# A change to a kernel

A Trainium2 kernel in Tile. Each change is traced through the code before it is run; then its result is given, and at the end why.

## The inputs

From the reference program:

~~~python
D_MODEL = 1024
BATCH = 1
SEQ = 512
DEPTH = 2
DEC_BATCH = 1
DEC_SEQ = 32
PAST_LEN = 1024
CHUNK = 64
N_A_LAYERS = DEPTH // 2
N_B_LAYERS = DEPTH - N_A_LAYERS
PLE_DIM = 256
D_FF = 2816
NORM_EPS = 1e-6
SSM_EXPAND = 2
D_INNER = SSM_EXPAND * D_MODEL
SSM_HEAD_DIM = 64
SSM_HEADS = D_INNER // SSM_HEAD_DIM
SSM_GROUPS = 4
SSM_HEADS_PER_GROUP = SSM_HEADS // SSM_GROUPS
D_STATE = 128
CONV_W = 4
CONV_DIM = D_INNER + 2 * SSM_GROUPS * D_STATE
IN_DIM = D_INNER + CONV_DIM + SSM_HEADS
SSD_CHUNK = CHUNK
SB_HEAD_DIM = 64
SB_HEADS = D_MODEL // SB_HEAD_DIM
SB_KV_HEADS = 4
SB_Q_PER_KV = SB_HEADS // SB_KV_HEADS
Q_BLOCK = 128
kernel_name = "yoco_mamba2_stickbreak_stream_step"
~~~

The reference program's inputs, by name, type and shape:

~~~text
x_prompt: float32 [1, 512, 1024]
x_sample: float32 [1, 32, 1024]
p_prompt: float32 [2, 1, 512, 256]
p_sample: float32 [2, 1, 32, 256]
state_ssm: float32 [1, 1, 32, 64, 128]
state_conv: float32 [1, 1, 3, 3072]
cache_k: float32 [1, 1024, 4, 64]
cache_v: float32 [1, 1024, 4, 64]
ffn_norm: float32 [2, 2, 1024]
ffn_w_gate: float32 [2, 2, 1024, 2816]
ffn_w_up: float32 [2, 2, 1024, 2816]
ffn_w_down: float32 [2, 2, 2816, 1024]
mix_norm: float32 [2, 1024]
ssm_w_in: float32 [1, 1024, 5152]
ssm_conv_w: float32 [1, 4, 3072]
ssm_conv_b: float32 [1, 3072]
ssm_dt_bias: float32 [1, 32]
ssm_a_log: float32 [1, 32]
ssm_d: float32 [1, 32]
ssm_norm: float32 [1, 2048]
ssm_w_out: float32 [1, 2048, 1024]
kv_norm: float32 [1024]
w_k: float32 [1024, 256]
w_v: float32 [1024, 256]
sb_w_q: float32 [1, 1024, 1024]
sb_w_o: float32 [1, 1024, 1024]
ple_norm: float32 [2, 1024]
ple_w_gate: float32 [2, 1024, 1024]
ple_w_proj: float32 [2, 256, 1024]
final_norm: float32 [1024]
~~~

## The kernel

This version passes the check below. Parts that the changes do not touch are left out, as marked.

~~~python
import concourse.bass as bass
import concourse.tile as tile
from concourse import mybir
F32 = mybir.dt.float32
F32R = mybir.dt.float32r
BF16 = mybir.dt.bfloat16
AF = mybir.ActivationFunctionType
ALU = mybir.AluOpType
P = 128
D = 1024
KC = D // P
TP = 512
TS = 32
T = TP + TS
H = T // 2
FF = 2816
NF = FF // P
GROUPS = ((0, 8), (8, 16), (16, 22))
NG = 4
NCH = 4
W = 547
SOFF = 515
PAST = 1024
EPS = 1e-6
BIG = -1.0e30
SP = 5
NORMS = {"f00": 0, "f01": 1, "f10": 2, "f11": 3, "m0": 4, "m1": 5, "kv": 6, "p0": 7, "p1": 8, "fin": 9}
def _body(tc, io):
    nc = tc.nc
    V, S, G, TE = nc.vector, nc.scalar, nc.gpsimd, nc.tensor
    from contextlib import ExitStack
    with ExitStack() as ctx:
        const = ctx.enter_context(tc.tile_pool(name="const", bufs=1))
        pool = ctx.enter_context(tc.tile_pool(name="pool", bufs=1))
        def halves(ap):
            return ap.rearrange("p (a b) -> p a b", a=2)
        xg = {}
        def open_xg():
            xg["st"] = ExitStack()
            xg["pool"] = xg["st"].enter_context(tc.tile_pool(name="xg", bufs=1, side="right", reuse_waits="tile"))
        open_xg()
        ctx.callback(lambda: xg["st"].close())
        gains = const.tile([P, 10, KC], F32, name="gains")
        nc.sync.dma_start(gains, io["gains"])
        x = [pool.tile([P, T], F32, tag=f"x{c}", name=f"x{c}") for c in range(KC)]
        vecs = const.tile([P, 24 * 4 + 24 + 16 + 16 + 2], F32, name="vecs")
# ... lines 47 to 53 left out
        hist = const.tile([P, 24, 3], F32, name="hist")
        nc.scalar.dma_start(hist, io["hist"])
        ones = const.tile([P, P], F32, name="ones")
        V.memset(ones, 1.0)
        epsb = const.tile([P, 1], F32, name="epsb")
        V.memset(epsb, EPS)
        ident = const.tile([P, P], F32, name="ident")
        G.affine_select(out=ident, in_=ones, compare_op=ALU.is_equal, fill=0.0, base=0, pattern=[[-1, P]], channel_multiplier=1)
        upper = const.tile([P, P], F32, name="upper")
        G.affine_select(out=upper, in_=ones, compare_op=ALU.is_ge, fill=0.0, base=0, pattern=[[1, P]], channel_multiplier=-1)
        identb = const.tile([P, P], BF16, name="identb")
        V.tensor_copy(identb, ident)
        def fetch_w(ap, n):
            raw = pool.tile([P, 1024], F32, tag="wraw", name="wraw", bufs=2)
            nc.sync.dma_start(raw[:, :n], ap)
            return raw
        def load_w(ap, n, eng=None, raw=None):
            if raw is None:
                raw = fetch_w(ap, n)
            hi = pool.tile([P, 1024], F32R, tag="whi", name="whi", bufs=2)
            S.activation(hi[:, :n], raw[:, :n], AF.Copy)
            lo = pool.tile([P, 1024], F32R, tag="wlo", name="wlo", bufs=2)
            (eng or V).tensor_tensor(out=lo[:, :n], in0=raw[:, :n], in1=hi[:, :n].bitcast(F32), op=ALU.subtract)
            return hi, lo
        def product(ps, wgt, xs, first=True, last=True, off=0):
            hi, lo = wgt
            n = len(xs)
            for k, (xh, xl) in enumerate(xs):
                wh = hi[:, off + k * P:off + (k + 1) * P]
                wl = lo[:, off + k * P:off + (k + 1) * P]
                steps = ((wh, xh), (wh, xl), (wl, xh))
                for j, (w, v) in enumerate(steps):
                    for a in range(2):
                        TE.matmul(ps[:, a, :H], w, v[:, a * H:(a + 1) * H],
                                  start=first and k == 0 and j == 0, stop=last and k == n - 1 and j == 2)
        def split(dst_hi, dst_lo, src):
            S.activation(dst_hi, src, AF.Copy)
            V.tensor_tensor(out=dst_lo, in0=src, in1=dst_hi.bitcast(F32), op=ALU.subtract)
# ... lines 92 to 96 left out
        class Norm:
            def __init__(self, name, ring=None, share=None):
                self.g = NORMS[name]
                self.name = name
                self.ring = ring
                self.share = share
                self.parts = [None] * KC
                self.acc = None
            def chunk(self, c):
                if self.ring is None:
                    h = xg["pool"].tile([P, T], F32R, tag=f"xh{c}", name=f"xh{c}")
                    l = xg["pool"].tile([P, T], F32R, tag=f"xl{c}", name=f"xl{c}")
                else:
                    h, l = self.ring()
                if self.share is None:
                    tag = "sq" if self.acc is not None else "acc"
                    sq = pool.tile([P, T], F32, tag=tag, name=tag, bufs=2 if tag == "sq" else 1)
# ... lines 114 to 121 left out
                self.parts[c] = (h, l)
            def scale(self, psum):
                if self.share is not None:
                    self.r = self.share.r
                else:
                    self.r = rsqrt_of(psum, [self.acc], D)
                return self.r
        def rsqrt_of(psum, accs, n, tag="r"):
# ... lines 130 to 133 left out
            y = pool.tile([P, T], F32, tag="sq", name="ry", bufs=2)
            S.activation(halves(y[:, :]), ps[:, :, :H], AF.Abs_reciprocal_sqrt, bias=epsb, scale=1.0 / n)
            m = pool.tile([P, T], F32, tag="sq", name="rm", bufs=2)
# ... lines 137 to 139 left out
            r = pool.tile([P, T], F32, tag=tag, name=tag)
            V.scalar_tensor_tensor(out=r, in0=m, scalar=1.5, in1=y, op0=ALU.add, op1=ALU.mult)
            return r
        def ffn(i, norm, after, psum, tmp, ring):
            r = None
            for lo_f, hi_f in GROUPS:
                hs = []
                for f in range(lo_f, hi_f):
# ... lines 148 to 156 left out
                    t = tmp.tile([P, T], F32, tag="ft", name="ft", bufs=2)
                    V.tensor_tensor(out=halves(t[:, :]), in0=pg[:, :, :H], in1=rv, op=ALU.mult)
                    S.activation(t, t, AF.Silu)
                    u = tmp.tile([P, T], F32, tag="fu", name="fu", bufs=2)
# ... lines 161 to 174 left out
        def ple_inputs(i, tmp):
            pr = tmp.tile([P, 2, T], F32, tag="plr", name="plr", bufs=1)
            nc.scalar.dma_start(pr, io["p"][i])
            ph = tmp.tile([P, 2, T], F32R, tag="plh", name="plh", bufs=1)
            pl = tmp.tile([P, 2, T], F32R, tag="pll", name="pll", bufs=1)
            split(ph, pl, pr)
            return [(ph[:, k, :], pl[:, k, :]) for k in range(2)]
        def ple(i, norm, after, psum, tmp):
            ps_in = ple_inputs(i, tmp)
            prj = tmp.tile([P, KC, T], F32, tag="plp", name="plp")
# ... lines 185 to 191 left out
            for m in range(KC):
# ... lines 193 to 197 left out
                t = tmp.tile([P, T], F32, tag="ft", name="ft", bufs=2)
# ... lines 199 to 203 left out
        def mamba(norm, after):
            with tc.tile_pool(name="mt", bufs=1, reuse_waits="tile") as tmp, \
                    tc.tile_pool(name="mp", bufs=2, space=bass.MemoryType.PSUM, reuse_waits="tile") as pm, \
                    tc.tile_pool(name="ma", bufs=4, space=bass.MemoryType.PSUM, reuse_waits="tile") as pa, \
                    tc.tile_pool(name="md", bufs=1, space=bass.MemoryType.DRAM) as pd:
                def psum():
                    return pm.tile([P, 2, 512], F32, tag="mm", name="mm")
                def aux():
                    return pa.tile([P, 512], F32, tag="aux", name="aux")
# ... lines 213 to 217 left out
                def hm(name, tag, bufs):
                    return tmp.tile([32, T], F32, tag=tag, name=name, bufs=bufs)
                acoef = const.tile([32, 1], F32, name="acoef")
# ... lines 221 to 254 left out
                acs_d = pd.tile([32, T], F32, name="acs_d")
                nc.scalar.dma_start(acs_d, acs)
                tok = tmp.tile([P, 5, 96], F32, tag="tok", name="tok")
# ... lines 258 to 262 left out
                cstate = tmp.tile([P, 24, 6], F32, tag="cstate", name="cstate")
                def conv_tile(j, unit, dst):
# ... lines 265 to 267 left out
                    u = tmp.tile([P, 550], F32, tag="cu", name="cu", bufs=2)
# ... lines 269 to 275 left out
                    cv = tmp.tile([P, W], F32, tag="cv", name="cv", bufs=2)
# ... lines 277 to 281 left out
                def in_proj(g):
                    o = {}
                    o["B"] = tmp.tile([P, W], F32, tag="B", name="B", bufs=2)
                    conv_tile(16 + g, 32 + g, o["B"])
                    o["C"] = tmp.tile([P, W], F32, tag="C", name="C", bufs=2)
                    conv_tile(20 + g, 36 + g, o["C"])
                    o["x"] = tmp.tile([P, 4, W], F32, tag="xs", name="xs", bufs=2)
                    for t in range(4):
                        conv_tile(4 * g + t, 16 + 4 * g + t, o["x"][:, t, :])
                    return o
                def in_proj_z(g):
                    z = tmp.tile([P, 4, T], F32, tag="z", name="z", bufs=1)
                    for t in range(4):
                        wgt = load_w(io["win"][4 * g + t], 1024)
                        ps = psum()
                        product(ps, wgt, norm.parts)
                        zt = tmp.tile([P, T], F32, tag="cv", name="zt", bufs=2)
                        V.tensor_tensor(out=halves(zt[:, :]), in0=ps[:, :, :H], in1=rv, op=ALU.mult)
                        S.activation(z[:, t, :], zt, AF.Silu)
                    return z
                def ssd(g, o):
                    y = tmp.tile([P, 4, T], F32, tag="y", name="y", bufs=1)
                    state = None
                    for c, (off, n) in enumerate(chunks):
# ... lines 306 to 308 left out
                        ab = tmp.tile([P, 8, n], F32, tag="ab", name="ab", bufs=2)
# ... lines 310 to 312 left out
                        cb = tmp.tile([P, P], F32, tag="cb", name="cb", bufs=1)
                        V.tensor_tensor(out=cb[:n, :n], in0=pc[:n, :n], in1=upper[:n, :n], op=ALU.mult)
                        ex = tmp.tile([P, 8, n], F32, tag="ex", name="ex", bufs=2)
# ... lines 316 to 322 left out
                        xd = tmp.tile([P, 8, 64], F32, tag="xd", name="xd", bufs=2)
                        V.tensor_tensor(out=xd[:n], in0=px[:n, :].rearrange("p (h d) -> p h d", d=64),
                                        in1=tok[:n, c, 32 + 8 * g:40 + 8 * g].unsqueeze(2).to_broadcast([n, 8, 64]), op=ALU.mult)
                        xw = tmp.tile([P, 8, 64], F32, tag="xw", name="xw", bufs=2)
# ... lines 327 to 330 left out
                        btok = tmp.tile([P, P], F32, tag="btok", name="btok", bufs=1)
                        V.tensor_copy(btok[:n, :], pb[:n, :P])
                        if sample:
                            state = tmp.tile([P, 8, 64], F32, tag="st", name="st", bufs=3)
                            nc.scalar.dma_start(state, io["ssm"][:, g * 512:(g + 1) * 512])
                        S.activation(ab, ab, AF.Exp)
                        fade = tmp.tile([P, 8, 1], F32, tag="fade", name="fade", bufs=2)
# ... lines 338 to 356 left out
                        new = tmp.tile([P, 8, 64], F32, tag="st", name="st", bufs=3)
# ... lines 358 to 369 left out
                def gnorm(g, y, z):
                    accs = []
                    for t in range(4):
                        (V if t % 2 else G).tensor_tensor(out=y[:, t, :], in0=y[:, t, :], in1=z[:, t, :], op=ALU.mult)
                        tag = "sq" if accs else "acc"
                        sq = pool.tile([P, T], F32, tag=tag, name=tag, bufs=2 if tag == "sq" else 1)
# ... lines 376 to 382 left out
                    for t in range(4):
                        V.scalar_tensor_tensor(out=y[:, t, :], in0=y[:, t, :], scalar=ssmg[:, 4 * g + t:4 * g + t + 1], in1=rg,
                                               op0=ALU.mult, op1=ALU.mult)
                        h = tmp.tile([P, T], F32R, tag="yh", name="yh", bufs=4)
                        l = tmp.tile([P, T], F32R, tag="yl", name="yl", bufs=4)
                        split(h, l, y[:, t, :])
                        parts.append((h, l))
                    return parts
                def out_proj(g, parts):
                    for m in range(KC):
                        if m % 2 == 0:
                            wgt = load_w(io["wout"][g, m // 2], 1024)
                        ps = psum()
                        product(ps, wgt, parts, off=(m % 2) * 512)
                        V.tensor_tensor(out=halves(x[m][:, :]), in0=ps[:, :, :H], in1=halves(x[m][:, :]), op=ALU.add)
                        if g == NG - 1:
                            after(m)
                cur = in_proj(0)
                waiting = None
                for g in range(NG):
                    y = ssd(g, cur)
                    if g + 1 < NG:
                        cur = in_proj(g + 1)
                    if waiting is not None:
                        out_proj(g - 1, waiting)
                    waiting = gnorm(g, y, in_proj_z(g))
                out_proj(NG - 1, waiting)
                nc.scalar.dma_start(io["conv"], cstate)
        def keys(norm, psum, tmp, kvp):
            kT, vT, vtok, kk, kl = [], [], [], [], []
            r = None
            for a in range(2):
                for which, lst in ((0, kT), (1, vT)):
# ... lines 416 to 420 left out
                    t = (tmp if which else kvp).tile([P, T], F32, tag=f"kv{which}{a}", name=f"kv{which}{a}")
# ... lines 422 to 424 left out
            for a in range(2):
                both = []
                low = kvp.tile([P, TP], F32R, name=f"kl{a}")
                for b in range(2):
                    own, other = slice(64 * b, 64 * b + 64), slice(64 - 64 * b, 128 - 64 * b)
                    t = kvp.tile([P, TP], F32R, name=f"kk{a}{b}")
                    S.activation(t[own, :], kT[a][own, :TP], AF.Copy)
                    V.tensor_tensor(out=low[own, :], in0=kT[a][own, :TP], in1=t[own, :].bitcast(F32), op=ALU.subtract)
                    S.activation(t[other, :], kT[a][own, :TP], AF.Copy)
                    both.append(t)
                kk.append(both)
                kl.append(low)
            for blk in range(5):
                n = P if blk < 4 else TS
                ps = psum()
                for a in range(2):
                    TE.transpose(ps[:n, 0, a * P:(a + 1) * P], vT[a][:, blk * P:blk * P + n], ident)
                t = kvp.tile([P, 256], F32, name=f"vt{blk}")
                V.tensor_copy(t[:n, :], ps[:n, 0, :256])
                vtok.append(t)
            return kT, kk, kl, vtok
        def attention(norm, after, kT, kk, kl, vtok):
            with ExitStack() as keep, \
                    tc.tile_pool(name="ap", bufs=1, space=bass.MemoryType.PSUM, reuse_waits="tile") as pp:
                qp = keep.enter_context(tc.tile_pool(name="aq", bufs=1, reuse_waits="tile"))
                def psum(tag="mm"):
                    return pp.tile([P, 2, 512], F32, tag=tag, name=tag, bufs=2 if tag == "z" else 1)
                qT = [qp.tile([P, 4, T], F32, name=f"qT{a}") for a in range(2)]
                def queries(a):
                    for c in range(4 * a, 4 * a + 4):
                        wgt = load_w(io["wq"][c], 1024)
                        ps = psum("z" if c in (1, 2) else "mm")
                        product(ps, wgt, norm.parts)
                        if c == 0:
                            norm.scale(lambda: psum("z"))
                        V.scalar_tensor_tensor(out=halves(qT[a][:, c % 4, :]), in0=ps[:, :, :H], scalar=0.125,
                                               in1=halves(norm.r[:, :]), op0=ALU.mult, op1=ALU.mult)
                def mix(a, tmp, tags):
                    parts = []
                    for e in range(4):
                        h = tmp.tile([P, T], F32R, name=f"oh{a}{e}")
                        l = tmp.tile([P, T], F32R, name=f"ol{a}{e}")
                        for i in range(2):
                            cols = slice(i * H, (i + 1) * H)
                            split(h[:, cols], l[:, cols], qT[a][:, e, cols])
                        parts.append((h, l))
                    for m in range(KC):
                        wgt = load_w(io["wo"][m, :, 512 * a:512 * a + 512], 512)
                        ps = psum(tags[m % len(tags)])
                        product(ps, wgt, parts)
                        V.tensor_tensor(out=halves(x[m][:, :]), in0=ps[:, :, :H], in1=halves(x[m][:, :]), op=ALU.add)
                        if a == 1:
                            after(m)
                with tc.tile_pool(name="at", bufs=1, reuse_waits="tile") as tmp:
                    ntri = tmp.tile([P, P], F32R, name="ntri")
                    nones = tmp.tile([P, P], F32R, name="nones")
                    tri = tmp.tile([P, P], F32, name="tri")
# ... lines 482 to 484 left out
                    mask = tmp.tile([P, 4, P], BF16, name="mask")
                    G.memset(mask, 0.0)
                    G.affine_select(out=mask, in_=mask, compare_op=ALU.is_gt, fill=BIG, base=0, pattern=[[0, 4], [1, P]], channel_multiplier=-1)
                    masks = tmp.tile([TS, 8, TS], BF16, name="masks")
                    G.memset(masks, 0.0)
                    G.affine_select(out=masks, in_=masks, compare_op=ALU.is_gt, fill=BIG, base=0, pattern=[[0, 8], [1, TS]], channel_multiplier=-1)
                    mask = mask[:, :, :].rearrange("p a b -> p (a b)")
                    masks = masks[:, :, :].rearrange("p a b -> p (a b)")
                    def query_parts(a):
                        qq = []
                        for b in range(2):
                            own, other = slice(64 * b, 64 * b + 64), slice(64 - 64 * b, 128 - 64 * b)
                            t = tmp.tile([P, 4, TP], F32R, tag=f"qq{b}", name=f"qq{b}")
                            for e in range(4):
                                S.activation(t[own, e, :], qT[a][own, e, :TP], AF.Copy)
                                V.tensor_tensor(out=t[other, e, :], in0=qT[a][own, e, :TP], in1=t[own, e, :].bitcast(F32), op=ALU.subtract)
                            qq.append(t)
                        return qq
                    turn = [0]
                    def softplus(t, z):
                        turn[0] += 1
                        if turn[0] % 2:
                            S.activation(t, z, AF.Abs)
                            S.activation(t, t, AF.Exp, scale=-1.0)
                            S.activation(t, t, AF.Ln, bias=1.0)
                            V.scalar_tensor_tensor(out=t, in0=z, scalar=0.0, in1=t, op0=ALU.max, op1=ALU.add)
                        else:
                            V.tensor_scalar(t, z, 40.0, None, op0=ALU.min)
                            S.activation(t, t, AF.Exp)
                            S.activation(t, t, AF.Ln, bias=1.0)
                            V.tensor_tensor(out=t, in0=z, in1=t, op=ALU.max)
                    def parts_tile(width):
                        return (tmp.tile([P, 2, width], F32R, tag="sh", name="sh", bufs=SP),
                                tmp.tile([P, 2, width], F32R, tag="sl", name="sl", bufs=SP))
                    def halve(sh, sl, t):
                        G.tensor_scalar(sh, t, 1.0, 0.0, op0=ALU.mult, op1=ALU.add)
                        V.tensor_tensor(out=sl, in0=t, in1=sh.bitcast(F32), op=ALU.subtract)
                    def add(out, lhsT, rhs, start=False, stop=False):
                        TE.matmul(out, lhsT, rhs, start=start, stop=stop, skip_group_check=True)
                    def cum(out, n, b, later, sh, sl):
                        for n2, h2, l2 in later:
                            add(out, nones[:n2, :n], h2[:n2, b, :])
                            add(out, nones[:n2, :n], l2[:n2, b, :])
                        add(out, ntri[:n, :n], sh[:n, b, :])
                        add(out, ntri[:n, :n], sl[:n, b, :], stop=True)
                    def prompt(a, qb, qq):
                        later = []
                        po = pp.tile([P, 512], F32, tag="o", name="o", bufs=2)
                        cols = slice(qb * P, (qb + 1) * P)
                        for kb in range(qb, -1, -1):
                            keys = slice(kb * P, (kb + 1) * P)
                            ps = psum("z")
                            sh, sl = parts_tile(512)
                            at = tmp.tile([P, 2, 512], F32, tag="at", name="at", bufs=2)
                            for b in range(2):
                                rows = slice(64 * b, 64 * b + 64)
                                z = ps[:, b, :]
                                zq = z.rearrange("p (e q) -> p e q", e=4)
                                add(zq, kk[a][b][:, keys], qq[b][:, :, cols], start=True)
                                add(zq, kl[a][rows, keys], qq[b][rows, :, cols])
                                if kb == qb:
                                    add(z, identb, mask)
                                t = tmp.tile([P, 512], F32, tag="zt", name="zt", bufs=3)
                                softplus(t, z)
                                halve(sh[:, b, :], sl[:, b, :], t)
                            for b in range(2):
                                cum(ps[:, b, :], P, b, later, sh, sl)
                                S.activation(at[:, b, :], ps[:, b, :], AF.Exp)
                            later.append((P, sh, sl))
                            for b in range(2):
                                kv = 2 * a + b
                                add(po[64 * b:64 * b + 64, :], vtok[kb][:, kv * 64:kv * 64 + 64], at[:, b, :],
                                    start=kb == qb, stop=kb == 0)
                        V.tensor_copy(qT[a][:, :, cols], po[:, :].rearrange("p (e q) -> p e q", e=4))
                    def sample(ax):
                        later = []
                        po = pp.tile([P, 512], F32, tag="o", name="o", bufs=2)
                        run = ax.tile([P, 2, 256], F32, name="run")
                        G.memset(run, 0.0)
                        for kb in range(PAST // P, -1, -1):
                            new = kb == PAST // P
                            n = TS if new else P
                            if not new:
                                kc = ax.tile([P, 2, P], F32, tag="kc", name="kc", bufs=3)
                                nc.scalar.dma_start(kc, io["kc"][:, :, kb * P:(kb + 1) * P])
                                vc = ax.tile([P, 256], F32, tag="vc", name="vc", bufs=3)
                                nc.scalar.dma_start(vc, io["vc"][:, kb, :])
                            ps = psum("z")
                            for a in range(2):
                                for b in range(2):
                                    rows = slice(64 * b, 64 * b + 64)
                                    key = kT[a][rows, TP:T] if new else kc[rows, a, :]
                                    add(ps[:n, b, a * P:(a + 1) * P].rearrange("p (e q) -> p e q", e=4), key, qT[a][rows, :, TP:T], start=a == 0)
                            if new:
                                for b in range(2):
                                    add(ps[:n, b, :256], identb[:n, :n], masks)
                            z = ps[:n, :, :256]
                            t = tmp.tile([P, 2, 256], F32, tag="zt", name="zt", bufs=3)
                            softplus(t[:n], z)
                            sh, sl = parts_tile(256)
                            halve(sh[:n], sl[:n], t[:n])
                            for b in range(2):
                                cum(ps[:n, b, :256], n, b, later, sh, sl)
                            at = tmp.tile([P, 2, 256], F32, tag="at", name="at", bufs=2)
                            S.activation(at[:n], z, AF.Exp)
                            if kb > 0:
                                G.tensor_tensor(out=run[:n], in0=run[:n], in1=t[:n], op=ALU.add)
                                rh, rl = parts_tile(256)
                                halve(rh, rl, run)
                                later = [(P, rh, rl)]
                            for a in range(2):
                                for b in range(2):
                                    kv = 2 * a + b
                                    vv = vtok[4][:TS, kv * 64:kv * 64 + 64] if new else vc[:, kv * 64:kv * 64 + 64]
                                    add(po[64 * b:64 * b + 64, a * P:(a + 1) * P], vv, at[:n, b, a * P:(a + 1) * P],
                                        start=new and a == 0, stop=kb == 0)
                        for a in range(2):
                            V.tensor_copy(qT[a][:, :, TP:T], po[:, a * P:(a + 1) * P].rearrange("p (e q) -> p e q", e=4))
                    queries(0)
                    tc.keep_in_program_order(S.preload_act_table_set("natural_log_exp_and_others"))
                    qq = query_parts(0)
                    for qb in (3, 0, 2, 1):
                        prompt(0, qb, qq)
                    queries(1)
                    xg["st"].close()
                    with tc.tile_pool(name="ax", bufs=1, reuse_waits="tile") as ax:
                        sample(ax)
                        qq = query_parts(1)
                        for qb in (3, 0, 2, 1):
                            prompt(1, qb, qq)
                        mix(0, ax, ("mm",))
                open_xg()
                op = keep.enter_context(tc.tile_pool(name="ao", bufs=1, reuse_waits="tile"))
                mix(1, op, ("mm", "z", "z"))
        def phase():
            st = ExitStack()
            tmp = st.enter_context(tc.tile_pool(name="ff", bufs=1, reuse_waits="tile"))
            pp = st.enter_context(tc.tile_pool(name="fp", bufs=4, space=bass.MemoryType.PSUM, reuse_waits="tile"))
            def psum():
                return pp.tile([P, 2, 512], F32, tag="mm", name="mm")
            def ring():
                return (tmp.tile([P, T], F32R, tag="hh", name="hh", bufs=12),
                        tmp.tile([P, T], F32R, tag="hl", name="hl", bufs=12))
            return st, psum, tmp, ring
        n00 = Norm("f00")
        for c in range(KC):
            n00.chunk(c)
        st, psum, tmp, ring = phase()
        nm0 = Norm("m0")
        ffn(0, n00, nm0.chunk, psum, tmp, ring)
        st.close()
        n01 = Norm("f01")
        mamba(nm0, n01.chunk)
        kvp = ctx.enter_context(tc.tile_pool(name="kvp", bufs=1, reuse_waits="tile"))
        st, psum, tmp, ring = phase()
        np0 = Norm("p0", ring=ring)
        ffn(1, n01, np0.chunk, psum, tmp, ring)
# ... lines 642 to 652 left out
        st, psum, tmp, ring = phase()
# ... lines 654 to 656 left out
        def last(c):
            tag = "sq" if fin["acc"] is not None else "acc"
            sq = pool.tile([P, T], F32, tag=tag, name=tag, bufs=2 if tag == "sq" else 1)
            S.activation(sq, x[c], AF.Square)
            if fin["acc"] is None:
                fin["acc"] = sq
            else:
                V.tensor_tensor(out=fin["acc"], in0=fin["acc"], in1=sq, op=ALU.add)
        ple(1, np1, last, psum, tmp)
        r = rsqrt_of(psum, [fin["acc"]], D)
        for c in range(KC):
            o = tmp.tile([P, T], F32, tag="out", name="out", bufs=4)
# ... lines 669 to 671 left out
def kernel(**inputs):
# ... lines 673 to 675 left out
    g = {k: np.asarray(v) for k, v in inputs.items()}
    def units(w):
        k, m = w.shape
        return w.reshape(k // P, P, m // P, P).transpose(2, 1, 0, 3).reshape(m // P, P, k)
    def rows(v):
        v = v.reshape(v.shape[:-1] + (v.shape[-1] // P, P))
        return np.moveaxis(v, -1, 0)
# ... lines 683 to 707 left out
    wq = g["sb_w_q"][0].reshape(D, 2, 2, 4, 64).transpose(0, 1, 3, 2, 4).reshape(D, D)
    a["wq"] = units(wq)
    wo = g["sb_w_o"][0].reshape(2, 2, 4, 64, D).transpose(0, 2, 1, 3, 4).reshape(D, D)
# ... lines 711 to 717 left out
    arrays, io = {}, {}
    for name, v in a.items():
        v = np.ascontiguousarray(v)
        arrays["in_" + name] = v
        io[name] = nc.dram_tensor("in_" + name, v.shape, mybir.dt.from_np(v.dtype), kind="ExternalInput").ap()
    for name, shape in outs.items():
        io[name] = nc.dram_tensor("out_" + name, shape, F32, kind="ExternalOutput").ap()
# ... lines 725 to 728 left out
    def state(v):
        return np.ascontiguousarray(v.reshape(P, 32, 64).transpose(1, 2, 0))[None, None]
    conv = r["out_conv"].transpose(2, 1, 0).reshape(6, 3072)
    kv = r["out_kv_out"].transpose(0, 3, 1, 2).reshape(2, T, 4, 64)
# ... lines 733 to 736 left out
~~~

## The check

Each version is built for the chip and then run in the instruction-level simulator with its race detector on. The run must end, and the outputs must be finite and agree with the reference within bounds. A version can fail by a data race, a semaphore race, a deadlock, NaN or inf, wrong values, a read of memory that it has not written, or a refusal by the build. The simulator fills memory that was never written with NaN and refuses most reads of bytes that still belong to an earlier tile. Tile gives a tile its slot at its first write; tiles of one tag take their slots in the order in which the code first writes them, while other ready work may be reordered; a deadlock over slots is found when the kernel is built.

## Change 1, to the kernel above

~~~diff
--- before.py
+++ after.py
@@ -24,10 +24,40 @@
 EPS = 1e-6
 BIG = -1.0e30
 SP = 5
+ORDERED = "TV"
 NORMS = {"f00": 0, "f01": 1, "f10": 2, "f11": 3, "m0": 4, "m1": 5, "kv": 6, "p0": 7, "p1": 8, "fin": 9}
+class Weave:
+    def __init__(self):
+        self.now, self.parts = 0.0, []
+    def add(self, gen):
+        self.parts.append([gen, 0.0])
+    def run(self):
+        while self.parts:
+            part = next((p for p in self.parts if p[1] <= self.now), None)
+            if part is None:
+                self.now = min(p[1] for p in self.parts)
+                continue
+            try:
+                cost, wait = next(part[0])
+                self.now += cost
+                part[1] = self.now + wait
+            except StopIteration:
+                self.parts.remove(part)
+POLL = (0.0, 0.25)
 def _body(tc, io):
     nc = tc.nc
-    V, S, G, TE = nc.vector, nc.scalar, nc.gpsimd, nc.tensor
+    ordered = set()
+    class Engine:
+        def __init__(self, name, engine):
+            self.name, self.engine = name, engine
+        def __getattr__(self, op):
+            def emit(*args, **kw):
+                ins = getattr(self.engine, op)(*args, **kw)
+                if self.name in ordered:
+                    tc.keep_in_program_order(ins)
+                return ins
+            return emit
+    V, S, G, TE = (Engine(n, e) for n, e in (("V", nc.vector), ("S", nc.scalar), ("G", nc.gpsimd), ("T", nc.tensor)))
     from contextlib import ExitStack
     with ExitStack() as ctx:
         const = ctx.enter_context(tc.tile_pool(name="const", bufs=1))
@@ -447,34 +477,29 @@
             with ExitStack() as keep, \
                     tc.tile_pool(name="ap", bufs=1, space=bass.MemoryType.PSUM, reuse_waits="tile") as pp:
                 qp = keep.enter_context(tc.tile_pool(name="aq", bufs=1, reuse_waits="tile"))
-                def psum(tag="mm"):
-                    return pp.tile([P, 2, 512], F32, tag=tag, name=tag, bufs=2 if tag == "z" else 1)
                 qT = [qp.tile([P, 4, T], F32, name=f"qT{a}") for a in range(2)]
-                def queries(a):
-                    for c in range(4 * a, 4 * a + 4):
-                        wgt = load_w(io["wq"][c], 1024)
-                        ps = psum("z" if c in (1, 2) else "mm")
-                        product(ps, wgt, norm.parts)
-                        if c == 0:
-                            norm.scale(lambda: psum("z"))
-                        V.scalar_tensor_tensor(out=halves(qT[a][:, c % 4, :]), in0=ps[:, :, :H], scalar=0.125,
-                                               in1=halves(norm.r[:, :]), op0=ALU.mult, op1=ALU.mult)
-                def mix(a, tmp, tags):
-                    parts = []
-                    for e in range(4):
-                        h = tmp.tile([P, T], F32R, name=f"oh{a}{e}")
-                        l = tmp.tile([P, T], F32R, name=f"ol{a}{e}")
-                        for i in range(2):
-                            cols = slice(i * H, (i + 1) * H)
-                            split(h[:, cols], l[:, cols], qT[a][:, e, cols])
-                        parts.append((h, l))
-                    for m in range(KC):
-                        wgt = load_w(io["wo"][m, :, 512 * a:512 * a + 512], 512)
-                        ps = psum(tags[m % len(tags)])
-                        product(ps, wgt, parts)
-                        V.tensor_tensor(out=halves(x[m][:, :]), in0=ps[:, :, :H], in1=halves(x[m][:, :]), op=ALU.add)
-                        if a == 1:
-                            after(m)
+                def logits():
+                    return pp.tile([P, 2, 512], F32, tag="z", name="z", bufs=3)
+                def bank(tag):
+                    return pp.tile([P, 512], F32, tag=tag, name=tag, bufs=1)
+                def query(c, a, ps, i):
+                    cols = slice(i * H, (i + 1) * H)
+                    V.scalar_tensor_tensor(out=qT[a][:, c % 4, cols], in0=ps, scalar=0.125, in1=norm.r[:, cols],
+                                           op0=ALU.mult, op1=ALU.mult)
+                def half_product(ps, wgt, parts, i):
+                    hi, lo = wgt
+                    for k, (xh, xl) in enumerate(parts):
+                        wh, wl = hi[:, k * P:(k + 1) * P], lo[:, k * P:(k + 1) * P]
+                        for j, (w, v) in enumerate(((wh, xh), (wh, xl), (wl, xh))):
+                            TE.matmul(ps[:, :H], w, v[:, i * H:(i + 1) * H], start=k == 0 and j == 0, stop=k == len(parts) - 1 and j == 2)
+                        yield 0.35, 0.0
+                def split_o(tmp, a, e):
+                    h = tmp.tile([P, T], F32R, name=f"oh{a}{e}")
+                    l = tmp.tile([P, T], F32R, name=f"ol{a}{e}")
+                    for i in range(2):
+                        cols = slice(i * H, (i + 1) * H)
+                        split(h[:, cols], l[:, cols], qT[a][:, e, cols])
+                    return h, l
                 with tc.tile_pool(name="at", bufs=1, reuse_waits="tile") as tmp:
                     ntri = tmp.tile([P, P], F32R, name="ntri")
                     nones = tmp.tile([P, P], F32R, name="nones")
@@ -527,95 +552,177 @@
                             add(out, nones[:n2, :n], l2[:n2, b, :])
                         add(out, ntri[:n, :n], sh[:n, b, :])
                         add(out, ntri[:n, :n], sl[:n, b, :], stop=True)
-                    def prompt(a, qb, qq):
-                        later = []
-                        po = pp.tile([P, 512], F32, tag="o", name="o", bufs=2)
-                        cols = slice(qb * P, (qb + 1) * P)
-                        for kb in range(qb, -1, -1):
-                            keys = slice(kb * P, (kb + 1) * P)
-                            ps = psum("z")
-                            sh, sl = parts_tile(512)
-                            at = tmp.tile([P, 2, 512], F32, tag="at", name="at", bufs=2)
+                    now = {"units": 0, "parts": 0, "o": True, "done": set()}
+                    def unit(a, qb, kb, st):
+                        while now["units"] == 3 or now["parts"] == SP or f"q{a}" not in now["done"]:
+                            yield POLL
+                        now["units"] += 1
+                        now["parts"] += 1
+                        cols, keys = slice(qb * P, (qb + 1) * P), slice(kb * P, (kb + 1) * P)
+                        ps = logits()
+                        sh, sl = parts_tile(512)
+                        for b in range(2):
+                            rows = slice(64 * b, 64 * b + 64)
+                            zq = ps[:, b, :].rearrange("p (e q) -> p e q", e=4)
+                            add(zq, kk[a][b][:, keys], qq[a][b][:, :, cols], start=True)
+                            add(zq, kl[a][rows, keys], qq[a][b][rows, :, cols])
+                            if kb == qb:
+                                add(ps[:, b, :], identb, mask)
+                        for b in range(2):
+                            t = tmp.tile([P, 512], F32, tag="zt", name="zt", bufs=4)
+                            softplus(t, ps[:, b, :])
+                            halve(sh[:, b, :], sl[:, b, :], t)
+                        st["later"].append((P, sh, sl))
+                        if kb == 0:
+                            now["done"].add(f"z{a}{qb}")
+                        yield 1.3 if kb == qb else 0.86, 6.5
+                        at = tmp.tile([P, 2, 512], F32, tag="at", name="at", bufs=2)
+                        for b in range(2):
+                            cum(ps[:, b, :], P, b, st["later"][:qb - kb], sh, sl)
+                            S.activation(at[:, b, :], ps[:, b, :], AF.Exp)
+                        now["units"] -= 1
+                        if kb == 0:
+                            now["parts"] -= qb + 1
+                        yield 0.86 * (1 + qb - kb), 1.3
+                        while st["next"] != kb or (kb == qb and not now["o"]):
+                            yield POLL
+                        if kb == qb:
+                            now["o"] = False
+                            st["o"] = bank("o")
+                        for b in range(2):
+                            kv = 2 * a + b
+                            add(st["o"][64 * b:64 * b + 64, :], vtok[kb][:, kv * 64:kv * 64 + 64], at[:, b, :], start=kb == qb, stop=kb == 0)
+                        st["next"] -= 1
+                        if kb == 0:
+                            V.tensor_copy(qT[a][:, :, cols], st["o"][:, :].rearrange("p (e q) -> p e q", e=4))
+                            now["o"] = True
+                            now["done"].add(f"o{a}{qb}")
+                        yield 0.86, 0.0
+                    def sample_unit(kb, st):
+                        while now["units"] == 3 or now["parts"] >= SP - 1 or "ax" not in now:
+                            yield POLL
+                        ax = now["ax"]
+                        now["units"] += 1
+                        now["parts"] += 2
+                        new = kb == PAST // P
+                        n = TS if new else P
+                        if not new:
+                            kc = ax.tile([P, 2, P], F32, tag="kc", name="kc", bufs=3)
+                            nc.sync.dma_start(kc, io["kc"][:, :, kb * P:(kb + 1) * P])
+                            vc = ax.tile([P, 256], F32, tag="vc", name="vc", bufs=3)
+                            nc.sync.dma_start(vc, io["vc"][:, kb, :])
+                        ps = logits()
+                        for a in range(2):
                             for b in range(2):
                                 rows = slice(64 * b, 64 * b + 64)
-                                z = ps[:, b, :]
-                                zq = z.rearrange("p (e q) -> p e q", e=4)
-                                add(zq, kk[a][b][:, keys], qq[b][:, :, cols], start=True)
-                                add(zq, kl[a][rows, keys], qq[b][rows, :, cols])
-                                if kb == qb:
-                                    add(z, identb, mask)
-                                t = tmp.tile([P, 512], F32, tag="zt", name="zt", bufs=3)
-                                softplus(t, z)
-                                halve(sh[:, b, :], sl[:, b, :], t)
+                                key = kT[a][rows, TP:T] if new else kc[rows, a, :]
+                                add(ps[:n, b, a * P:(a + 1) * P].rearrange("p (e q) -> p e q", e=4), key, qT[a][rows, :, TP:T], start=a == 0)
+                        if new:
                             for b in range(2):
-                                cum(ps[:, b, :], P, b, later, sh, sl)
-                                S.activation(at[:, b, :], ps[:, b, :], AF.Exp)
-                            later.append((P, sh, sl))
+                                add(ps[:n, b, :256], identb[:n, :n], masks)
+                        z = ps[:n, :, :256]
+                        t = tmp.tile([P, 2, 256], F32, tag="zt", name="zt", bufs=4)
+                        softplus(t[:n], z)
+                        sh, sl = parts_tile(256)
+                        halve(sh[:n], sl[:n], t[:n])
+                        later = st["later"]
+                        if new:
+                            st["run"] = ax.tile([P, 2, 256], F32, name="run")
+                            G.memset(st["run"], 0.0)
+                        if kb > 0:
+                            run = st["run"]
+                            G.tensor_tensor(out=run[:n], in0=run[:n], in1=t[:n], op=ALU.add)
+                            rh, rl = parts_tile(256)
+                            halve(rh, rl, run)
+                            st["later"] = [(P, rh, rl)]
+                        yield 0.9, 5.5
+                        for b in range(2):
+                            cum(ps[:n, b, :256], n, b, later, sh, sl)
+                        at = tmp.tile([P, 2, 256], F32, tag="at", name="at", bufs=2)
+                        S.activation(at[:n], z, AF.Exp)
+                        now["units"] -= 1
+                        now["parts"] -= 1 if new else 3 if kb == 0 else 2
+                        yield 0.9, 1.0
+                        while st["next"] != kb or (new and not now["o"]):
+                            yield POLL
+                        if new:
+                            now["o"] = False
+                            st["o"] = bank("o")
+                        po = st["o"]
+                        for a in range(2):
                             for b in range(2):
                                 kv = 2 * a + b
-                                add(po[64 * b:64 * b + 64, :], vtok[kb][:, kv * 64:kv * 64 + 64], at[:, b, :],
-                                    start=kb == qb, stop=kb == 0)
-                        V.tensor_copy(qT[a][:, :, cols], po[:, :].rearrange("p (e q) -> p e q", e=4))
-                    def sample(ax):
-                        later = []
-                        po = pp.tile([P, 512], F32, tag="o", name="o", bufs=2)
-                        run = ax.tile([P, 2, 256], F32, name="run")
-                        G.memset(run, 0.0)
-                        for kb in range(PAST // P, -1, -1):
-                            new = kb == PAST // P
-                            n = TS if new else P
-                            if not new:
-                                kc = ax.tile([P, 2, P], F32, tag="kc", name="kc", bufs=3)
-                                nc.scalar.dma_start(kc, io["kc"][:, :, kb * P:(kb + 1) * P])
-                                vc = ax.tile([P, 256], F32, tag="vc", name="vc", bufs=3)
-                                nc.scalar.dma_start(vc, io["vc"][:, kb, :])
-                            ps = psum("z")
+                                vv = vtok[4][:TS, kv * 64:kv * 64 + 64] if new else vc[:, kv * 64:kv * 64 + 64]
+                                add(po[64 * b:64 * b + 64, a * P:(a + 1) * P], vv, at[:n, b, a * P:(a + 1) * P], start=new and a == 0, stop=kb == 0)
+                        st["next"] -= 1
+                        if kb == 0:
                             for a in range(2):
-                                for b in range(2):
-                                    rows = slice(64 * b, 64 * b + 64)
-                                    key = kT[a][rows, TP:T] if new else kc[rows, a, :]
-                                    add(ps[:n, b, a * P:(a + 1) * P].rearrange("p (e q) -> p e q", e=4), key, qT[a][rows, :, TP:T], start=a == 0)
-                            if new:
-                                for b in range(2):
-                                    add(ps[:n, b, :256], identb[:n, :n], masks)
-                            z = ps[:n, :, :256]
-                            t = tmp.tile([P, 2, 256], F32, tag="zt", name="zt", bufs=3)
-                            softplus(t[:n], z)
-                            sh, sl = parts_tile(256)
-                            halve(sh[:n], sl[:n], t[:n])
-                            for b in range(2):
-                                cum(ps[:n, b, :256], n, b, later, sh, sl)
-                            at = tmp.tile([P, 2, 256], F32, tag="at", name="at", bufs=2)
-                            S.activation(at[:n], z, AF.Exp)
-                            if kb > 0:
-                                G.tensor_tensor(out=run[:n], in0=run[:n], in1=t[:n], op=ALU.add)
-                                rh, rl = parts_tile(256)
-                                halve(rh, rl, run)
-                                later = [(P, rh, rl)]
-                            for a in range(2):
-                                for b in range(2):
-                                    kv = 2 * a + b
-                                    vv = vtok[4][:TS, kv * 64:kv * 64 + 64] if new else vc[:, kv * 64:kv * 64 + 64]
-                                    add(po[64 * b:64 * b + 64, a * P:(a + 1) * P], vv, at[:n, b, a * P:(a + 1) * P],
-                                        start=new and a == 0, stop=kb == 0)
+                                V.tensor_copy(qT[a][:, :, TP:T], po[:, a * P:(a + 1) * P].rearrange("p (e q) -> p e q", e=4))
+                            now["o"] = True
+                            now["done"].add("s")
+                        yield 0.43, 0.0
+                    def later_queries():
+                        for c in range(4, KC):
+                            wgt = load_w(io["wq"][c], 1024)
+                            for i in range(2):
+                                ps = bank("f")
+                                yield from half_product(ps, wgt, norm.parts, i)
+                                query(c, 1, ps[:, :H], i)
+                        xg["st"].close()
+                        now["ax"] = keep2.enter_context(tc.tile_pool(name="ax", bufs=1, reuse_waits="tile"))
+                        while not all(f"z0{qb}" in now["done"] for qb in range(4)):
+                            yield POLL
+                        qq.append(query_parts(1))
+                        yield 0.0, 6.0
+                        now["done"].add("q1")
+                    def first_mix():
+                        while "s" not in now["done"] or not all(f"o0{qb}" in now["done"] for qb in range(4)):
+                            yield POLL
+                        parts = [split_o(now["ax"], 0, e) for e in range(4)]
+                        yield 0.0, 3.0
+                        for m in range(KC):
+                            wgt = load_w(io["wo"][m, :, :512], 512)
+                            for i in range(2):
+                                ps = bank("f")
+                                yield from half_product(ps, wgt, parts, i)
+                                cols = slice(i * H, (i + 1) * H)
+                                V.tensor_tensor(out=x[m][:, cols], in0=ps[:, :H], in1=x[m][:, cols], op=ALU.add)
+                    for c in range(4):
+                        wgt = load_w(io["wq"][c], 1024)
+                        ps = logits()
+                        product(ps, wgt, norm.parts)
+                        if c == 0:
+                            norm.scale(logits)
+                        for i in range(2):
+                            query(c, 0, ps[:, i, :H], i)
+                    tc.keep_in_program_order(S.preload_act_table_set("natural_log_exp_and_others"))
+                    qq = [query_parts(0)]
+                    now["done"].add("q0")
+                    ordered.update(ORDERED)
+                    with ExitStack() as keep2:
+                        weave = Weave()
                         for a in range(2):
-                            V.tensor_copy(qT[a][:, :, TP:T], po[:, a * P:(a + 1) * P].rearrange("p (e q) -> p e q", e=4))
-                    queries(0)
-                    tc.keep_in_program_order(S.preload_act_table_set("natural_log_exp_and_others"))
-                    qq = query_parts(0)
-                    for qb in (3, 0, 2, 1):
-                        prompt(0, qb, qq)
-                    queries(1)
-                    xg["st"].close()
-                    with tc.tile_pool(name="ax", bufs=1, reuse_waits="tile") as ax:
-                        sample(ax)
-                        qq = query_parts(1)
-                        for qb in (3, 0, 2, 1):
-                            prompt(1, qb, qq)
-                        mix(0, ax, ("mm",))
+                            for qb in (3, 0, 2, 1):
+                                st = {"later": [], "next": qb}
+                                for kb in range(qb, -1, -1):
+                                    weave.add(unit(a, qb, kb, st))
+                            if a == 0:
+                                st = {"later": [], "next": PAST // P}
+                                for kb in range(PAST // P, -1, -1):
+                                    weave.add(sample_unit(kb, st))
+                        weave.add(later_queries())
+                        weave.add(first_mix())
+                        weave.run()
+                    ordered.clear()
                 open_xg()
                 op = keep.enter_context(tc.tile_pool(name="ao", bufs=1, reuse_waits="tile"))
-                mix(1, op, ("mm", "z", "z"))
+                parts = [split_o(op, 1, e) for e in range(4)]
+                for m in range(KC):
+                    wgt = load_w(io["wo"][m, :, 512:], 512)
+                    ps = logits()
+                    product(ps, wgt, parts)
+                    V.tensor_tensor(out=halves(x[m][:, :]), in0=ps[:, :, :H], in1=halves(x[m][:, :]), op=ALU.add)
+                    after(m)
         def phase():
             st = ExitStack()
             tmp = st.enter_context(tc.tile_pool(name="ff", bufs=1, reuse_waits="tile"))
~~~

### Trace

1. The diff, hunk by hunk.
   - Hunk 1 adds `ORDERED = "TV"`, the `Weave` emitter, `POLL`, and an `Engine` wrapper that calls `tc.keep_in_program_order(ins)` for names in `ordered`.
   - Hunk 2 removes `psum`, `queries` and `mix`. It adds `logits` (tag `z`, 2 banks, bufs 3), `bank` (tags `o` and `f`, 1 bank, bufs 1), `query`, `half_product` and `split_o`.
   - Hunk 3 turns `prompt` and `sample` into the generators `unit` and `sample_unit`. `zt` goes to bufs 4, `at` stays at bufs 2, and `sh`/`sl` stay at 5.
   - It also adds `later_queries` and `first_mix`, and moves the kc/vc loads to `nc.sync`.
   - The last mix is written out over `logits()`.

2. PSUM space. `z` takes 3 x 2 = 6 banks, `o` takes 1 and `f` takes 1, which makes 8. The Trainium skill gives 8 banks of 2 KiB per partition, so it fits. In SBUF `zt` gains one 2 KiB buffer; no total can be formed from the printed lines.

3. Operands. `half_product` writes `ps[:, :H]`, 272 fp32 or 1088 bytes, inside one bank. `query` reads one PSUM input plus `norm.r` in SBUF, and `first_mix` adds one PSUM input to `x`. GpSimd touches only `sh`, `t` and `run`, all in SBUF. These are legal for the engines used.

4. Names and first reads. `qq` is assigned before `weave.run()`, and `qq.append(query_parts(1))` comes before `now["done"].add("q1")`. `ax` is set before any sample unit passes `"ax" not in now`. Can `st["later"][:qb - kb]` be too short? Only if a later kb starts first. Start pollers are scanned in list order, and polls cost 0. A start or stage 2 costs at least 0.86, more than the poll wait of 0.25, so every poller is ready again after a state change and the earliest in the list wins. The order holds.

5. Which limits guard which slots? `now["units"]` counts from the first stage to the second, which covers `z`. `now["parts"]` covers `sh`/`sl`. `now["o"]` covers the single `o` slot. Nothing counts `at`: `at = tmp.tile([P, 2, 512], F32, tag="at", name="at", bufs=2)` is written in stage 2 and last read in stage 3, and between them stands `while st["next"] != kb or (kb == qb and not now["o"])`. Question: can two `at` tiles be held by units waiting for `o`, while the owner of `o` needs a third? The weave is deterministic, so it can be run by hand. U is a prompt unit with a=0, V one with a=1, and S a sample unit.

6. First trips. U33 runs at 0 to 1.3, U32 to 2.16, U31 to 3.02, and units is 3. U30 polls, and `later_queries` advances in steps of 0.35 to 7.92.
   - U33 stage 2 ends at 8.78, U32 stage 2 at 10.50, U33 stage 3 at 11.36, U31 stage 2 at 13.94, and U32 stage 3 at 14.80.
   - U30 starts, to 15.66; U31 stage 3 ends at 16.52; U00 starts, to 17.82, with parts 5.
   - After 13 query steps (22.37), U30 stage 2 runs to 25.81 and U00 stage 2 to 26.67. Both `at` slots are held.
   - U22 starts, to 27.97. Then U30 stage 3 frees `o` (28.83), and U00 follows (29.69). No third `at` was needed.

7. Middle trips. U21 and U20 start, to 31.41. U22 stage 2 runs at 34.56, and U11 starts, to 36.72. U22 stage 3 follows, then U21 stage 2 (39.30) and U20 stage 2 (41.88), with two `at` held. U21 stage 3 ends at 42.74, U10 starts, to 43.60, U20 stage 3 ends at 44.46, and U11 stage 2 at 45.32. U11 and U10 finish by 54.36. The group of a=0 closes cleanly.

8. Sample begins. `later_queries` needs 64 steps and reaches the last at 58.56. It then opens `ax`, appends `query_parts(1)`, and yields `0.0, 6.0`, so it resumes at 64.56.
   - At 58.81 S8 starts (units 1, parts 2), to 59.71.
   - S7 starts (units 2, parts 4), to 60.61. S6 is refused by `now["parts"] >= SP - 1`.
   - At 64.56 `q1` is set. At 64.61 S6 is still refused, but V33 tests `now["parts"] == SP`; 4 is not 5, so it starts (units 3, parts 5), to 65.91, and is due at 72.41.
   - S8 stage 2 ends at 66.81 (parts 4), and S7 stage 2 at 67.71 (units 1, parts 2).
   - S6 starts (units 2, parts 4), to 68.61, due at 74.11.
   - S8 stage 3 sets `now["o"] = False` and takes `bank("o")`. S7 stage 3 follows, to 69.47. S5 is refused with parts 4.
   - V32 starts (units 3, parts 5), to 70.33, due at 76.83.

9. Next in the same run. V33 stage 2 at 72.41 writes an `at` tile. Its stage 3 has `kb == qb` and `now["o"]` False, so it polls until S0 releases `o`.
   - S6 stage 2 at 74.11 writes the other `at` (units 1, parts 3).
   - S5 starts (parts 5), to 75.91, due at 81.41.
   - S6 stage 3 at about 76.0 reads its `at`, whose slot can be released.
   - V32 stage 2 at 76.83 writes an `at` in that slot. Its stage 3 needs `st["next"] == 2`, and it is still 3 because V33 has not added.
   - Both `at` slots now belong to V33 and V32.

10. S5 stage 2 at 81.41 emits `S.activation(at[:n], z, AF.Exp)` into a third `at` tile. The slot comes free only after V33's or V32's `add(st["o"]...)`. V33's add is emitted after S0's closing `V.tensor_copy`, and its `bank("o")` needs the only `o` slot, which the sample's tile holds until that copy. The copy needs S5's add, which reads S5's `at`. The cycle: S5's `at` waits on V33's add, which waits on the `o` slot, which waits on S0's copy, which waits on S5's add, which waits on S5's `at`.

11. Could other ready work break it? The scalar engine is not in `ordered`, but no reordering helps: `at` tiles are first written in code order, and S5's comes after V33's and V32's. TensorE is held to emission order too, where S5's add precedes V33's. The generators themselves do run on to the end, because the Python counters know nothing of `at`, so emission finishes and the cycle remains in the traced program.

12. Remaining places. The `f` bank is used by `later_queries` and then `first_mix`, one tile at a time, each evacuated before the next write. `qq` slots are retaken only after every `z0` mark, when all a=0 stage-1 reads are emitted. The kc/vc tiles at bufs 3 have their last reads in stage 3 of sample units, which run in order. The final mix uses `logits()` after `ordered.clear()`. None of these fails before step 10.

13. Weighing. The slot cycle over `at` and `o` follows from the fixed emission order, so it holds on every schedule. No earlier fault was found in the printed lines. The forecast is a deadlock over slots, reported at the build.

Verdict before the run: it deadlocks (chance of passing: 4 in 100).

### Result

The version deadlocked.

~~~text
DeadlockException: Deadlock detected!
Tile wraw_19775 (needed by I-19776, InstDMACopy from kernel.py::98) is waiting for a slot of tag 'wraw' (without tag= or offset=, a tile's tag is its name) of pool 'pool' (bufs=2); all of that tag's slots are held by wraw_19612, wraw_19646.
Tile vc_19293 (needed by I-19294, InstDMACopy from kernel.py::613) is waiting for a slot of tag 'vc' (without tag= or offset=, a tile's tag is its name) of pool 'ax' (bufs=3); all of that tag's slots are held by vc_19171, vc_19219, vc_19256.
Tile at_19215 (needed by I-19216, InstActivation from kernel.py::55) is waiting for a slot of tag 'at' (without tag= or offset=, a tile's tag is its name) of pool 'at' (bufs=2); all of that tag's slots are held by at_19152, at_19196.
Tile kc_19365 (needed by I-19366, InstDMACopy from kernel.py::611) is waiting for a slot of tag 'kc' (without tag= or offset=, a tile's tag is its name) of pool 'ax' (bufs=3); all of that tag's slots are held by kc_19254, kc_19291, kc_19328.
If the tiles on a line above must be live at the same time, raise bufs= for their tag or give some of them another tag.
  line 832, in kernel: with tile.TileContext(nc) as tc:
~~~

## Trying a fix

Step 10 found it: `at_19215` is S5's tile; `at_19152` and `at_19196` are V33's and V32's, stuck behind the sample's `o`. The `kc`, `vc` and `wraw` waits likely follow. Starting a=1 units after S0, as list order intends, and counting `at` cures the overtaking.

~~~diff
--- before.py
+++ after.py
@@ -553,5 +553,5 @@
                         add(out, ntri[:n, :n], sh[:n, b, :])
                         add(out, ntri[:n, :n], sl[:n, b, :], stop=True)
-                    now = {"units": 0, "parts": 0, "o": True, "done": set()}
+                    now = {"units": 0, "parts": 0, "at": 0, "o": True, "done": set()}
                     def unit(a, qb, kb, st):
                         while now["units"] == 3 or now["parts"] == SP or f"q{a}" not in now["done"]:
@@ -577,4 +577,7 @@
                             now["done"].add(f"z{a}{qb}")
                         yield 1.3 if kb == qb else 0.86, 6.5
+                        while now["at"] == 2:
+                            yield POLL
+                        now["at"] += 1
                         at = tmp.tile([P, 2, 512], F32, tag="at", name="at", bufs=2)
                         for b in range(2):
@@ -598,4 +601,5 @@
                             now["o"] = True
                             now["done"].add(f"o{a}{qb}")
+                        now["at"] -= 1
                         yield 0.86, 0.0
                     def sample_unit(kb, st):
@@ -636,5 +640,10 @@
                             halve(rh, rl, run)
                             st["later"] = [(P, rh, rl)]
+                        if kb == 0:
+                            now["done"].add("zs")
                         yield 0.9, 5.5
+                        while now["at"] == 2:
+                            yield POLL
+                        now["at"] += 1
                         for b in range(2):
                             cum(ps[:n, b, :256], n, b, later, sh, sl)
@@ -661,4 +670,5 @@
                             now["o"] = True
                             now["done"].add("s")
+                        now["at"] -= 1
                         yield 0.43, 0.0
                     def later_queries():
@@ -675,4 +685,6 @@
                         qq.append(query_parts(1))
                         yield 0.0, 6.0
+                        while "zs" not in now["done"]:
+                            yield POLL
                         now["done"].add("q1")
                     def first_mix():
~~~

Every a=1 unit now starts after S0, so its second stage follows S0's and no `at` waits on an `o` the sample still needs. The counter makes each `at` write follow the `add` that frees its slot. The risk is a poll that never ends, but both stages run in list order. By hand, at most three `vc` tiles are live during the sample. Buffers do not grow. A hidden numeric or space fault remains possible. Chance of passing: 83 in 100.

The patched version passed the check.

The pass bears out the patch, which was not run on a chip: the fault is cured. The wait for `zs` and the `at` counter passed together, so neither is proven alone. By the code, the counter alone would leave S5 polling without end while V33 and V32 hold both counts. Given up is the start of a=1 units among the sample's; by the code, holding back their second stage until S0's would have sufficed for `at`, but that form was not run. `vc`, read as late as stage 3, still has no counter; the sample's third stages run in list order, so a fourth `vc` would wait for an `add` that does not depend on it.

## Why change 1 failed

The deciding rule is that first writes of one tag go in code order into a limited number of slots; it comes from the check as stated. Before the change the code order itself protected these lines: in `prompt` and `sample` each block's `at` was written and then read by its `add` calls before the next block, and a chain had copied `po` out before the next chain began.

On a chip. The build stops while the instructions are being ordered, so no program exists and nothing reaches a chip.

The trace in hindsight. The forecast was right. Step 5 found the uncounted tag, and steps 8 to 10 decided it. Recounting the weave gives the trace's times: 27 query steps before U30's stage 2, 64 in all at 58.56, V33's stage 2 at 72.41, V32's at 76.83, S5's at 81.41. The message's ids fit that order.

Step 12 is false in "the kc/vc tiles at bufs 3 have their last reads in stage 3 of sample units": that holds for `vc`, but `kc` is last read in stage 1, as `key` of the logits `add`. Its finding that neither is an earlier fault stands, and the patched version passed with both at bufs 3.

To carry over. When serial loops are woven into generators that share small tile tags, check for each tag that the last read which frees a slot does not depend, through another tag's slot or an engine's program order, on the write that waits for it. A guard from first write to last read helps only if a holder waiting for a second slot cannot block the owner of that slot.
